# A change to a kernel

A Trainium2 kernel in Tile for eight cores. Each change is traced through the code before it is run; then its result is given, and at the end why.

## The inputs

From the reference program:

~~~python
D_MODEL = 1024
BATCH = 1
SEQ = 1024
DEPTH = 1
ATT_HEADS = 8
ATT_HEAD_DIM = 64
ATT_WIDTH = ATT_HEADS * ATT_HEAD_DIM
Q_BLOCK = 128
FORGET_BIAS_CENTER = 2.0
GM_GROUPS = 4
GM_GROUP_DIM = 128
GM_WIDTH = GM_GROUPS * GM_GROUP_DIM
GM_CHUNK = 128
PEER_HEADS = 8
PEER_KEY_DIM = 256
PEER_HALF = PEER_KEY_DIM // 2
N_KEYS = 128
N_EXPERTS = N_KEYS * N_KEYS
PEER_TOPK = 16
PEER_TOK_BLOCK = 128
IN_COLS = 3 * ATT_WIDTH + ATT_HEADS + 2 * GM_WIDTH + 2 * D_MODEL
SPLIT_POINTS = (ATT_WIDTH, 2 * ATT_WIDTH, 3 * ATT_WIDTH, 3 * ATT_WIDTH + ATT_HEADS,
                3 * ATT_WIDTH + ATT_HEADS + 2 * GM_WIDTH,
                3 * ATT_WIDTH + ATT_HEADS + 2 * GM_WIDTH + D_MODEL)
EPS = 1e-6
kernel_name = "fox_gmlp_peer_adaln_hybrid"
_drawn_inputs = setup_float32
def setup_float32(seed: int = 0) -> dict:
    key = jax.random.key(0)
    ks = jax.random.split(key, 20)
    nrm = jax.random.normal
    L, D = DEPTH, D_MODEL
    return {
        "x": nrm(ks[0], (BATCH, SEQ, D), jnp.float32),
        "c": nrm(ks[1], (BATCH, D), jnp.float32),
        "w_mod": nrm(ks[2], (L, D, 6 * D), jnp.float32) * (0.5 * D ** -0.5),
        "b_mod": nrm(ks[3], (L, 6 * D), jnp.float32) * 0.02,
        "norm1_g": 1.0 + 0.05 * nrm(ks[4], (L, D), jnp.float32),
        "w_in": nrm(ks[5], (L, D, IN_COLS), jnp.float32) * D ** -0.5,
        "b_forget": FORGET_BIAS_CENTER + 0.5 * nrm(ks[6], (L, ATT_HEADS), jnp.float32),
        "ln_v_g": 1.0 + 0.05 * nrm(ks[7], (L, GM_WIDTH), jnp.float32),
        "w_spatial": nrm(ks[8], (L, GM_GROUPS, GM_CHUNK, GM_CHUNK), jnp.float32) * GM_CHUNK ** -0.5,
        "b_spatial": 1.0 + 0.1 * nrm(ks[9], (L, GM_GROUPS, GM_CHUNK), jnp.float32),
        "w_branch_a": nrm(ks[10], (L, ATT_WIDTH, D), jnp.float32) * ATT_WIDTH ** -0.5,
        "w_branch_b": nrm(ks[11], (L, GM_WIDTH, D), jnp.float32) * GM_WIDTH ** -0.5,
        "w_out": nrm(ks[12], (L, D, D), jnp.float32) * D ** -0.5,
        "norm2_g": 1.0 + 0.05 * nrm(ks[13], (L, D), jnp.float32),
        "w_query": nrm(ks[14], (L, D, PEER_HEADS * PEER_KEY_DIM), jnp.float32) * D ** -0.5,
        "sub_keys": nrm(ks[15], (L, PEER_HEADS, 2, N_KEYS, PEER_HALF), jnp.float32) * PEER_HALF ** -0.5,
        "expert_u": nrm(ks[16], (L, N_EXPERTS, D), jnp.float32) * D ** -0.5,
        "expert_v": nrm(ks[17], (L, N_EXPERTS, D), jnp.float32) * PEER_HEADS ** -0.5,
        "final_g": 1.0 + 0.05 * nrm(ks[18], (D,), jnp.float32),
    }
def setup_float32(seed=0):
    import zlib
    import numpy as np
    out = dict(_drawn_inputs(seed))
    spreads = {}
    factors = {'b_mod': 3.358,
     'norm1_g': 4.522,
     'b_forget': 2.716,
     'ln_v_g': 8.0,
     'b_spatial': 4.318,
     'norm2_g': 14.066}
    for name, (base, spread) in spreads.items():
        noise = np.random.default_rng([zlib.crc32(name.encode()), seed]).standard_normal(out[name].shape)
        drawn = base * np.exp(spread * noise) if base else spread * noise
        out[name] = __import__('jax').numpy.asarray(drawn.astype(out[name].dtype))
    for name, factor in factors.items():
        out[name] = (out[name] * factor).astype(out[name].dtype)
    return out
def setup_inputs():
    return {k: jnp.asarray(v).astype(jnp.bfloat16) for k, v in setup_float32(0).items()}
~~~

## The kernel

This version passes the check below. Parts that the changes do not touch are left out, as marked.

~~~python
import numpy as np
import ml_dtypes
import concourse.bass as bass
from concourse import mybir
AF = mybir.ActivationFunctionType
OP = mybir.AluOpType
AX = mybir.AxisListType
F32 = mybir.dt.float32
BF16 = mybir.dt.bfloat16
I32 = mybir.dt.int32
U16 = mybir.dt.uint16
PS = bass.MemoryType.PSUM
GROUPS = [list(range(8))]
EPS = 1e-6
CORES = ("core_a", "core_b", "hbm")
TC = 16
def input_shard_spec():
    return {
        "w_mod": (None, None, CORES),
        "b_mod": (None, CORES),
        "b_forget": (None, CORES),
        "expert_u": (None, CORES, None),
        "expert_v": (None, CORES, None),
    }
def _consts():
    bf = ml_dtypes.bfloat16
    ident = np.eye(128, dtype=np.float32)
    tri = np.triu(np.ones((128, 128), np.float32))
    neg = np.where(np.arange(128)[None, :] > np.arange(128)[:, None], -1e30, 0.0).astype(np.float32)
    mask = np.zeros((112, 8), np.float32)
    for r in range(24):
# ... lines 32 to 34 left out
    iota = np.tile(np.arange(128, dtype=np.int32), (128, 1))
    iob = np.repeat(np.arange(128, dtype=np.float32), TC)[None, :]
    return dict(
        identb=ident.astype(bf), identf=ident, tri=tri, neg=neg.astype(bf), negt=neg.T.astype(bf),
        mask=mask, iota=iota, iob=iob.astype(bf),
    )
def kernel(tc, ins, outs):
    nc = tc.nc
    out = outs[0]
    V, A, T, G, S = nc.vector, nc.scalar, nc.tensor, nc.gpsimd, nc.sync
    KB = 1024
    pid = nc.sync.partition_id()
    cd = {k: nc.inline_tensor(np.ascontiguousarray(v), name="k_" + k) for k, v in _consts().items()}
    with (
        tc.tile_pool(name="m", bufs=1) as m,
        tc.tile_pool(name="sm", bufs=1) as sm,
        tc.tile_pool(name="psum", bufs=1, space=PS) as psum,
    ):
        def at(kb, shape, dt, name, bufs=1):
            return m.tile(shape, dt, name=name, tag=name, offset=int(kb * KB), bufs=bufs)
        def ps1(shape, dt=F32, name="ps1"):
            return psum.tile(shape, dt, name=name, tag="b1", bufs=4)
        def ps2(shape, dt=F32, name="ps2"):
            return psum.tile(shape, dt, name=name, tag="b2", bufs=2)
        identb = sm.tile([128, 128], BF16, name="identb")
        identf = sm.tile([128, 128], F32, name="identf")
        iota = sm.tile([128, 128], I32, name="iota")
        mod_cols = sm.tile([128, 48], F32, name="mod_cols")
        ng = sm.tile([128, 2, 8], BF16, name="ng")
        mhalf = sm.tile([128, 1], F32, name="mhalf")
        epst = sm.tile([128, 1], F32, name="epst")
        c_sb = sm.tile([128, 8], BF16, name="c_sb")
        bfor = sm.tile([128, 1], BF16, name="bfor")
        mask8 = sm.tile([112, 8], F32, name="mask8")
        tiles = (tc, ins, out, nc, pid, cd, at, ps1, ps2, m, sm)
        with tc.manual_schedule():
            _body(*tiles, identb, identf, iota, mod_cols, ng, mhalf, epst, c_sb, bfor, mask8)
def _body(tc, ins, out, nc, pid, cd, at, ps1, ps2, m, sm, identb, identf, iota, mod_cols, ng, mhalf, epst, c_sb, bfor,
          mask8):
    V, A, T, G, S = nc.vector, nc.scalar, nc.tensor, nc.gpsimd, nc.sync
    KB = 1024
    A.preload_act_table_set("natural_log_exp_and_others")
    S.dma_start(out=c_sb[:], in_=ins["c"][0, :].rearrange("(p k) -> p k", p=128))
    w_mod = at(90, [128, 8, 768], BF16, "w_mod")
    wmd = ins["w_mod"][0].rearrange("(p k) m -> p k m", p=128)
    S.dma_start(out=w_mod[:, 0:4], in_=wmd[:, 0:4])
    S.dma_start(out=w_mod[:, 4:8], in_=wmd[:, 4:8])
    b_mod = at(50, [1, 768], BF16, "b_mod")
    S.dma_start(out=b_mod[:], in_=ins["b_mod"][:, :])
    S.dma_start(out=identb[:], in_=cd["identb"][:, :])
    def ring(name):
        return m.tile([128, 1024], BF16, name=name, tag="ring", offset=122 * KB, bufs=8)
    xs = []
    wall = at(146, [128, 8, 577], BF16, "wall")
    w_in = ins["w_in"][0].rearrange("(k p) c -> p k c", p=128)
    def xload(b):
        xt = ring("xt")
        S.dma_start(out=xt[:], in_=ins["x"][0, b * 128:(b + 1) * 128, :])
        xs.append(xt)
    def wload(c0, c1, src):
        S.dma_start(out=wall[:, :, c0:c1], in_=w_in[:, :, bass.ds(src, c1 - c0)])
    for b in range(4):
        xload(b)
    wload(128, 192, pid * 64 + 1024)
    wload(192, 193, pid + 1536)
    wload(0, 64, pid * 64)
    wload(64, 128, pid * 64 + 512)
    for b in range(4, 8):
        xload(b)
    wload(193, 321, pid * 128 + 1544)
    for w, nm in enumerate(("norm1_g", "norm2_g")):
        A.dma_start(out=ng[:, w, :], in_=ins[nm][0, :].rearrange("(k p) -> p k", p=128))
    A.dma_start(out=bfor[:], in_=ins["b_forget"][0:1, 0:1].broadcast_to([128, 1]))
    A.dma_start(out=identf[:], in_=cd["identf"][:, :])
    tri = at(6, [128, 128], F32, "tri")
    neg = at(4, [128, 128], BF16, "neg")
    negt = at(4.25, [128, 128], BF16, "negt")
    lng = at(6.5, [128, 512], BF16, "lng")
    wsp = at(7.5, [128, 4, 128], BF16, "wsp")
    bsp = at(8.5, [128, 4, 128], BF16, "bsp")
    S.dma_start(out=mask8[:], in_=cd["mask"][:, :])
    S.dma_start(out=tri[:], in_=cd["tri"][:, :])
    S.dma_start(out=neg[:], in_=cd["neg"][:, :])
    S.dma_start(out=negt[:], in_=cd["negt"][:, :])
    wload(321, 449, pid * 128 + 2568)
    wload(449, 577, pid * 128 + 3592)
    S.dma_start(out=wsp[:], in_=ins["w_spatial"][0].rearrange("g t s -> t g s"))
    S.dma_start(out=lng[:], in_=ins["ln_v_g"][0:1, :].broadcast_to([128, 512]))
    S.dma_start(out=bsp[:], in_=ins["b_spatial"][0:1].broadcast_to([128, 4, 128]))
    V.memset(mhalf[:], -0.5)
    V.memset(epst[:], EPS)
    qT = at(186.5, [112, 1024], BF16, "qT")
    kT = at(188.5, [112, 1024], BF16, "kT")
    vb = at(199.75, [128, 8, 65], BF16, "vb")
    one = sm.tile([128, 128], F32, name="one")
    lf = sm.tile([128, 9], F32, name="lf")
    cp = sm.tile([128, 88], BF16, name="cp")
    mp = sm.tile([128, 112], BF16, name="mp")
# ... lines 133 to 140 left out
    sc = sm.tile([128, 8], F32, name="sc")
    sil = sm.tile([128, 8], BF16, name="sil")
    A.activation(sc[:], c_sb[:], AF.Exp, scale=-1.0)
    V.tensor_scalar(sc[:], sc[:], 1.0, None, OP.add)
    V.reciprocal(sc[:], sc[:])
    V.tensor_tensor(sil[:], sc[:], c_sb[:], OP.mult)
    mrow = at(52, [1, 768], F32, "mrow")
    pms = [ps1([1, 384], name="pm") for _ in range(2)]
    for k in range(8):
        for j in range(2):
            T.matmul(pms[j][:], sil[:, k:k + 1], w_mod[:, k, j * 384:(j + 1) * 384], start=k == 0, stop=k == 7)
    for j in range(2):
        V.tensor_tensor(mrow[:, j * 384:(j + 1) * 384], pms[j][:], b_mod[:, j * 384:(j + 1) * 384], OP.add)
    mod8 = at(56, [8, 768], F32, "mod8")
    with tc.collective(replica_groups=GROUPS, shared_outs=[mod8[:]], sems=1) as cc:
        inc = cc.remote_dma_broadcast_einops(
            mod8[:], mrow[:], remote_sem=cc.sems[0], repeat="R p f -> S (R p) f")
        cc.wait_inc(cc.sems[0], inc, acquire=[mod8[:]])
    xT = at(74, [128, 8, 1024], BF16, "xT")
    ssq = sm.tile([128, 8], F32, name="ssq")
    rst = sm.tile([128, 8], F32, name="rst")
    a1 = sm.tile([128, 8], F32, name="a1")
    a2 = sm.tile([128, 8], F32, name="a2")
    shb = sm.tile([128, 8, 2], BF16, name="shb")
    wm = at(155.25, [128, 8, 577], BF16, "wm")
    for b in range(8):
        junk = at(190.5, [128, 1024], BF16, "junk")
        A.activation(junk[:], xs[b][:], AF.Square, accum_out=ssq[:, b:b + 1])
        pt = ps1([128, 8, 128], BF16, name="pt")
        for k in range(8):
            T.transpose(pt[:, k, :], xs[b][:, k * 128:(k + 1) * 128], identb[:])
        V.tensor_copy(xT[:, :, b * 128:(b + 1) * 128], pt[:])
    A.activation(rst[:], ssq[:], AF.Ln, scale=1.0 / 1024, bias=epst[:])
    A.activation(rst[:], rst[:], AF.Exp, scale=-0.5)
    pmc = ps1([128, 6, 8], name="pmc")
    for j in range(6):
        T.transpose(pmc[:, j, :], mod8[:, j * 128:(j + 1) * 128], identf[0:8, 0:8])
    V.tensor_copy(mod_cols[:].rearrange("p (r j) -> p j r", j=6), pmc[:])
    V.scalar_tensor_tensor(a1[:], mod_cols[:, 8:16], 1.0, ng[:, 0, :], OP.add, OP.mult)
    V.tensor_copy(shb[:, :, 0], mod_cols[:, 0:8])
    V.tensor_tensor(shb[:, :, 1], mod_cols[:, 0:8], shb[:, :, 0], OP.subtract)
    for k in range(8):
        V.tensor_scalar(wm[:, k, 0:193], wall[:, k, 0:193], a1[:, k:k + 1], None, OP.mult)
    rhl = sm.tile([128, 8, 2], BF16, name="rhl")
    V.tensor_copy(rhl[:, :, 0], rst[:])
    V.tensor_tensor(rhl[:, :, 1], rst[:], rhl[:, :, 0], OP.subtract)
    V.scalar_tensor_tensor(a2[:], mod_cols[:, 32:40], 1.0, ng[:, 1, :], OP.add, OP.mult)
    for k in range(8):
        A.activation(wm[:, k, 193:321], wall[:, k, 193:321], AF.Copy, scale=a1[:, k:k + 1])
    for k in range(8):
        G.tensor_scalar(wm[:, k, 321:577], wall[:, k, 321:577], a1[:, k:k + 1], None, OP.mult)
    keysT = at(0, [128, 16, 128], BF16, "keysT")
    def keys_tr(l8):
        pk = ps1([128, 8, 128], BF16, name="pk")
        for n in range(8):
            T.transpose(pk[:, n, :], kn[:, l8 * 8 + n, :], identb[:])
        A.copy(keysT[:].rearrange("d l (a j) -> d j l a", j=16)[:, l8 * 8:l8 * 8 + 8],
               pk[:].rearrange("d j (l a) -> d j l a", a=8))
    uT = at(10, [128, 8, 2048], BF16, "uT")
    uns = {}
    def uload(e):
        uns[e] = ring("un")
        return S.dma_start(out=uns[e][:], in_=ins["expert_u"][0, e * 128:(e + 1) * 128, :])
    def after(late, early):
        tc.add_manual_dep(late.ins, early.ins.name, mybir.DependencyInfo(
            mybir.DependencyClass.Sync, mybir.DependencyReason.DATA), reason="issue order of loads and exchanges")
    def utr(e, eng, big=False):
        pu = (ps2 if big else ps1)([128, 8, 128], BF16, name="pu")
        for k in range(8):
            T.transpose(pu[:, k, :], uns[e][:, k * 128:(k + 1) * 128], identb[:])
        if eng is A:
            A.copy(uT[:, :, e * 128:(e + 1) * 128], pu[:])
        elif eng is V:
            V.tensor_copy(uT[:, :, e * 128:(e + 1) * 128], pu[:])
        else:
            return pu
    kn = at(98, [128, 16, 128], BF16, "kn")
    S.dma_start(out=kn[:], in_=ins["sub_keys"][0].rearrange("h p (a j) d -> (h p a) j d", j=16))
    for e in range(8):
        uload(e)
    wb = at(138, [128, 4, 1024], BF16, "wb")
    S.dma_start(out=wb[:], in_=ins["w_branch_b"][0].rearrange("(k p) m -> p k m", p=128))
    wa = at(90, [128, 4, 1024], BF16, "wa")
    S.dma_start(out=wa[:], in_=ins["w_branch_a"][0].rearrange("(k p) m -> p k m", p=128))
    x_own = at(180.5, [128, 1024], BF16, "x_own")
    S.dma_start(out=x_own[:], in_=ins["x"][0, bass.ds(pid * 128, 128), :])
    wo = at(106, [128, 8, 1024], BF16, "wo")
    S.dma_start(out=wo[:], in_=ins["w_out"][0].rearrange("(k p) m -> p k m", p=128))
    mdram = nc.dram_tensor("mod_scratch", [8, 768], F32)
    mflat = mdram[:, :].rearrange("r f -> (r f)")
    S.dma_start(out=mdram[:, :], in_=mod8[:])
    g1row = at(176.5, [128, 1024], F32, "g1row")
    S.dma_start(out=g1row[:], in_=mflat[2048:3072].unsqueeze(0).broadcast_to([128, 1024]))
    pbv = ps1([128, 65], name="pbv")
    for k in range(8):
        for w in range(2):
            T.matmul(pbv[:], shb[:, k, w:w + 1].broadcast_to([128, 128]), wall[:, k, 128:193],
                     start=k + w == 0, stop=k + w == 8)
    pbq = ps1([128, 2], name="pbq")
    for k in range(8):
        T.matmul(pbq[:], wall[:, k, 0:128], shb[:, k, :], start=k == 0, stop=k == 7)
    vbias = sm.tile([128, 65], F32, name="vbias")
    biasq = sm.tile([128, 1], F32, name="biasq")
    bias3 = sm.tile([128, 3], F32, name="bias3")
    bq8 = sm.tile([128, 1], F32, name="bq8")
    fbias = sm.tile([128, 1], F32, name="fbias")
    V.tensor_copy(vbias[:], pbv[:])
    V.tensor_tensor(fbias[:], vbias[:, 64:65], bfor[:], OP.add)
    V.tensor_reduce(biasq[:], pbq[:], AX.X, OP.add)
    V.tensor_scalar(bq8[:], biasq[:], 0.125, None, OP.mult)
    pv = ps2([128, 8, 128], name="pv")
    for b in range(8):
        for k in range(8):
            T.matmul(pv[:, b, 0:65], xT[:, k, b * 128:(b + 1) * 128], wm[:, k, 128:193], start=k == 0, stop=k == 7)
    prb = ps2([128, 8, 128], name="prb")
    for b in range(8):
        for w in range(2):
            T.matmul(prb[:, b, :], rhl[:, b, w:w + 1].broadcast_to([128, 128]), identb[:], start=w == 0, stop=w == 1)
    rb = at(182.5, [128, 1024], F32, "rb")
    pqs = []
    def qkmm(h):
        pq = ps1([128, 512], name="pq")
        for k in range(8):
            T.matmul(pq[:], wm[:, k, 0:128], xT[:, k, h * 512:(h + 1) * 512], start=k == 0, stop=k == 7)
        pqs.append(pq)
    qkmm(0)
    vt = at(195, [128, 8, 65], F32, "vt")
    fl = sm.tile([128, 8], F32, name="fl")
    nab = sm.tile([128, 8], F32, name="nab")
    lex = sm.tile([128, 8], F32, name="lex")
# ... lines 271 to 284 left out
    def qk_evac(h):
        hs = slice(h * 512, (h + 1) * 512)
        qk = at(170.5, [128, 512], F32, "qk", bufs=2)
        V.tensor_tensor(qk[:], pqs[h][:], rb[:, hs], OP.mult)
        A.activation(qT[0:64, hs], qk[0:64, :], AF.Identity, scale=0.125, bias=bq8[0:64, :])
        A.activation(kT[0:64, hs], qk[64:128, :], AF.Identity, bias=biasq[64:128, :])
    zs = at(164.5, [128, 8, 128], BF16, "zs")
    zgs = [at(166.5 + 2 * n, [128, 8, 128], BF16, "zg%d" % n) for n in range(2)]
    def zmm(n, h):
        pz = ps1([128, 512], name="pz")
        for k in range(8):
            T.matmul(pz[:], wm[:, k, 193 + n * 128:321 + n * 128], xT[:, k, h * 512:(h + 1) * 512],
                     start=k == 0, stop=k == 7)
        return pz
    zts = {}
    def zcopy(h, pz):
        zts[h] = at(66 + 2 * h, [128, 512], F32, "zt0%d" % h)
        A.copy(zts[h][:], pz[:])
    def zevac(n, h, pz):
        zt = at(70, [128, 512], F32, "zt", bufs=2)
        V.tensor_tensor(zt[:], pz[:], rb[:, h * 512:(h + 1) * 512], OP.mult)
        return A.activation(zgs[n - 1][:, h * 4:(h + 1) * 4, :], zt[:].rearrange("p (b t) -> p b t", b=4), AF.Identity,
                     bias=bias3[:, n:n + 1])
    r1 = sm.tile([128, 8], F32, name="r1")
    r2 = sm.tile([128, 8], F32, name="r2")
# ... lines 310 to 317 left out
    def cumrows(hf):
        ms = slice(4 * hf, 4 * hf + 4)
        V.tensor_tensor(kT[64:88, hf * 512:(hf + 1) * 512].rearrange("p (b k) -> p b k", b=4),
                        pct[64:88, :].unsqueeze(1).broadcast_to([24, 4, 128]),
                        mask8[64:88, ms].unsqueeze(2).broadcast_to([24, 4, 128]), OP.mult)
# ... lines 323 to 331 left out
    mxs = sm.tile([128, 8], F32, name="mxs")
    mres = sm.tile([128, 8], F32, name="mres")
# ... lines 334 to 340 left out
    def smm(i):
        n = (i + 1) * 128
        sp = ps2([128, 1024], name="sp")
        for c0 in range(0, n, 512):
            c1 = min(n, c0 + 512)
            last = c1 == n
            T.matmul(sp[:, c0:c1], qT[0:88, i * 128:n], kT[0:88, c0:c1], start=True, stop=not last)
            if last:
                T.matmul(sp[:, i * 128:n], identb[:], neg[:], start=False, stop=True)
        return sp
    def smx(i, sp):
        V.tensor_reduce(mxs[:, i:i + 1], sp[:, 0:(i + 1) * 128], AX.X, OP.max, negate=True)
    def mparts(hf):
        ms = slice(4 * hf, 4 * hf + 4)
        V.tensor_copy(mp[:, 96 + 4 * hf:100 + 4 * hf], mxs[:, ms])
        V.tensor_tensor(mres[:, ms], mxs[:, ms], mp[:, 96 + 4 * hf:100 + 4 * hf], OP.subtract)
        V.tensor_copy(mp[:, 104 + 4 * hf:108 + 4 * hf], mres[:, ms])
        pmt = ps1([112, 128], BF16, name="pmt")
        T.transpose(pmt[:], mp[:], identb[:])
        return pmt
    def mrows(hf, pmt):
        V.tensor_tensor(qT[96:112, hf * 512:hf * 512 + 512].rearrange("p (b k) -> p b k", b=4),
                        pmt[96:112, :].unsqueeze(1).broadcast_to([16, 4, 128]),
                        mask8[96:112, 4 * hf:4 * hf + 4].unsqueeze(2).broadcast_to([16, 4, 128]), OP.mult)
    def pexp(hf, j):
        q0 = max(j * 128, hf * 512)
        n = hf * 512 + 512 - q0
        st_ = ps1([128, 512], name="st_")
        diag = j >= 4 * hf
        T.matmul(st_[:, 0:n], kT[:, j * 128:(j + 1) * 128], qT[:, q0:q0 + n], start=True, stop=not diag)
        if diag:
            T.matmul(st_[:, 0:128], identb[:], negt[:], start=False, stop=True)
        o = off[hf, j]
        A.activation(pT[:, o:o + n // 128, :], st_[:, 0:n].rearrange("p (b q) -> p b q", q=128), AF.Exp)
    yT = at(151, [128, 1024], BF16, "yT")
    def pvy(hf):
        py = ps1([128, 4, 128], name="py")
        for i in range(4 * hf, 4 * hf + 4):
            for j in range(i + 1):
                T.matmul(py[:, i % 4, 0:65], pT[:, off[hf, j] + i - max(j, 4 * hf), :], vb[:, j, :],
                         start=j == 0, stop=j == i)
        return py
    def yout(hf, py):
        rs = sm.tile([128, 4], F32, name="rs", tag="rs", bufs=2)
        ysc = at(153, [128, 4, 2, 64], BF16, "ysc", bufs=2)
        V.reciprocal(rs[:], py[:, :, 64])
        V.tensor_tensor(ysc[:], py[:, :, 0:64].unsqueeze(2).broadcast_to([128, 4, 2, 64]),
                        rs[:].unsqueeze(2).unsqueeze(3).broadcast_to([128, 4, 2, 64]), OP.mult)
        pyt = ps1([128, 4, 128], BF16, name="pyt")
        for i in range(4):
            T.transpose(pyt[:, i, :], ysc[:, i].rearrange("t w d -> t (w d)"), identb[:])
        return V.tensor_copy(yT[:, hf * 512:(hf + 1) * 512].rearrange("p (b q) -> p b q", b=4), pyt[:])
# ... lines 393 to 438 left out
    def wqload(n):
        w = at(42 + 8 * n, [128, 2, 2048], BF16, "wq%d" % n)
        wqs.append(w)
        return S.dma_start(out=w[:], in_=wqd[:, 2 * n:2 * n + 2])
    wqload(0)
    rv = sm.tile([128, 1], F32, name="rv")
    st = sm.tile([128, 6], F32, name="st")
    mv = sm.tile([128, 2], F32, name="mv")
# ... lines 447 to 450 left out
    with tc.collective(replica_groups=GROUPS, shared_outs=[zr[:], ya[:], zgr[0][:], zgr[1][:]], sems=4) as cc:
        inc1 = cc.remote_dma_broadcast_einops(ya[:], yT[:], remote_sem=cc.sems[1], rearrange=a2a)
        inc0 = cc.remote_dma_broadcast_einops(
            zr[:], zs[:].rearrange("p r t -> p (r t)"), remote_sem=cc.sems[0], rearrange=a2a)
        cc.wait_inc(cc.sems[0], inc0, acquire=[zr[:]])
        zevac(1, 0, zmm(1, 0))
        pw = ps1([128, 4, 128], BF16, name="pw")
# ... lines 458 to 464 left out
        for g in range(4):
            T.transpose(pvv[:, g, :], zr[:, 4 + g, :], identb[:])
        V.bn_stats(st[:], pvv[:].rearrange("p g t -> p (g t)"))
        V.bn_aggr(mv[:], st[:])
        V.tensor_scalar(rv[:], mv[:, 1:2], EPS, None, OP.add)
        G.tensor_tensor(rv[:], rv[:], mhalf[:], OP.pow)
        zevac(2, 0, zmm(2, 0))
        V.tensor_scalar(vl[:], pvv[:].rearrange("p g t -> p (g t)"), mv[:, 0:1], rv[:], OP.subtract, OP.mult)
        V.tensor_tensor(vl2[:], vl[:], lng[:], OP.mult)
        g_done = zevac(2, 1, zmm(2, 1))
        cc.wait_inc(cc.sems[1], inc1, acquire=[ya[:]])
        inc3 = cc.remote_dma_broadcast_einops(
            zgr[1][:], zgs[1][:].rearrange("p r t -> p (r t)"), remote_sem=cc.sems[3], rearrange=a2a)
        cc.wait_inc(cc.sems[2], inc2, acquire=[zgr[0][:]])
        cc.wait_inc(cc.sems[3], inc3, acquire=[zgr[1][:]])
    after(wqload(1), g_done)
    wqload(2)
# ... lines 482 to 485 left out
    for n in range(2):
        A.activation(gts[n][:], zgr[n][:], AF.Tanh, scale=0.5)
    pmx = ps1([128, 4, 128], name="pmx")
    for g in range(4):
        T.matmul(pmx[:, g, :], vl2[:, g * 128:(g + 1) * 128], wsT[:, g, :], start=True, stop=True)
    ybf = at(158.5, [128, 4, 128], F32, "ybf")
    ybT = at(149, [128, 4, 128], BF16, "ybT")
    V.tensor_tensor(ybf[:], pmx[:], bsp[:], OP.add)
    V.tensor_tensor(ybT[:], ybf[:], zr[:, 0:4, :], OP.mult)
    ma = at(186.5, [128, 8, 128], F32, "ma")
    mb = at(182.5, [128, 8, 128], F32, "mb")
    mgT = at(190.5, [128, 8, 128], BF16, "mgT")
    pa = ps2([128, 8, 128], name="pa")
    for n in range(8):
        for k in range(4):
            T.matmul(pa[:, n, :], wa[:, k, n * 128:(n + 1) * 128], yp[:, k, :], start=k == 0, stop=k == 3)
    pb = ps2([128, 8, 128], name="pb")
    for n in range(8):
        for k in range(4):
            T.matmul(pb[:, n, :], wb[:, k, n * 128:(n + 1) * 128], ybT[:, k, :], start=k == 0, stop=k == 3)
    V.scalar_tensor_tensor(ma[:], gts[0][:], 1.0, pa[:], OP.add, OP.mult)
    for n in range(0, 8, 4):
        V.scalar_tensor_tensor(mb[:, n:n + 4], gts[1][:, n:n + 4, :], 1.0, pb[:, n:n + 4], OP.add, OP.mult)
        V.tensor_tensor(mgT[:, n:n + 4], ma[:, n:n + 4], mb[:, n:n + 4], OP.add)
    utr(4, A)
    h2T = at(4, [128, 8, 128], BF16, "h2T")
    x1 = at(6, [128, 1024], F32, "x1")
    ss2 = sm.tile([128, 2], F32, name="ss2")
    rs2 = sm.tile([128, 1], F32, name="rs2")
    t1 = at(192.5, [128, 1024], F32, "t1")
    for h in range(2):
        hs = slice(h * 512, (h + 1) * 512)
        po = ps1([128, 512], name="po")
        for k in range(8):
            T.matmul(po[:], mgT[:, k, :], wo[:, k, hs], start=k == 0, stop=k == 7)
        V.tensor_tensor(t1[:, hs], po[:], g1row[:, hs], OP.mult)
        V.tensor_tensor(x1[:, hs], t1[:, hs], x_own[:, hs], OP.add)
        jk = at(164.5, [128, 512], BF16, "jk")
        A.activation(jk[:], x1[:, hs], AF.Square, accum_out=ss2[:, h:h + 1])
    keys_tr(0)
    keys_tr(1)
    utr(5, A)
    utr(6, A, True)
    for e in range(12, 15):
        uload(e)
    S.dma_start(out=iota[:], in_=cd["iota"][:, :])
    iob = at(186.5, [128, 128, TC], BF16, "iob")
    S.dma_start(out=iob[:].rearrange("p i t -> p (i t)"), in_=cd["iob"][0:1, :].broadcast_to([128, 128 * TC]))
    V.tensor_tensor(rs2[:], ss2[:, 0:1], ss2[:, 1:2], OP.add)
    V.tensor_scalar(rs2[:], rs2[:], 1.0 / 1024, EPS, OP.mult, OP.add)
    G.tensor_tensor(rs2[:], rs2[:], mhalf[:], OP.pow)
    xn2 = at(197, [128, 1024], BF16, "xn2")
    V.tensor_scalar(xn2[:], x1[:], rs2[:], None, OP.mult)
    phs = [ps1([128, 4, 128], BF16, name="ph") for _ in range(2)]
    for k in range(8):
        T.transpose(phs[k // 4][:, k % 4, :], xn2[:, k * 128:(k + 1) * 128], identb[:])
    for k in range(4):
        V.tensor_scalar(h2T[:, k, :], phs[0][:, k, :], a2[:, k:k + 1], mod_cols[:, 24 + k:25 + k], OP.mult, OP.add)
    for k in range(4, 8):
        h2_done = A.activation(h2T[:, k, :], phs[1][:, k - 4, :], AF.Identity, scale=a2[:, k:k + 1],
                               bias=mod_cols[:, 24 + k:25 + k])
    h2all = at(74, [128, 8, 8, 128], BF16, "h2all")
    with tc.collective(replica_groups=GROUPS, shared_outs=[h2all[:]], sems=1) as cc:
        inc = cc.remote_dma_broadcast_einops(
            h2all[:].rearrange("p r k t -> p r (k t)"), h2T[:].rearrange("p k t -> p (k t)"),
            remote_sem=cc.sems[0], repeat="R p f -> S p R f")
        cc.wait_inc(cc.sems[0], inc, acquire=[h2all[:]])
    act = at(90, [128, 16, 8, 128], BF16, "act")
    units = [(e, th) for th in range(2) for e in range(16)]
    def unit(n):
        for e, th in units[:n]:
            pe = ps1([128, 4, 128], name="pe")
            for k in range(8):
                T.matmul(pe[:], uT[:, k, e * 128:(e + 1) * 128], h2all[:, th * 4:(th + 1) * 4, k, :],
                         start=k == 0, stop=k == 7)
            A.activation(act[:, e, th * 4:(th + 1) * 4, :], pe[:], AF.Gelu_apprx_tanh)
        del units[:n]
    top = at(190.5, [128, 16, 16], F32, "top")
    qhl = {}
    def query(l4):
        pq2 = ps1([128, 4, 128], name="pq2")
        for n in range(4):
            l = l4 * 4 + n
            for k in range(8):
                T.matmul(pq2[:, n, :], wqs[k // 2][:, k % 2, l * 128:(l + 1) * 128], h2T[:, k, :], start=k == 0, stop=k == 7)
        qh = at(162.5, [128, 4, 128], BF16, "qh", bufs=4)
        ql = at(166.5, [128, 4, 128], BF16, "ql", bufs=4)
        A.copy(qh[:], pq2[:])
        V.tensor_tensor(ql[:], pq2[:], qh[:], OP.subtract)
        qhl[l4] = qh, ql
    def score(l8):
        sk = at(170.5, [128, 8, 128], F32, "sk", bufs=2)
        psc = ps2([128, 8, 128], name="psc")
        for n in range(8):
            qh, ql = qhl[(l8 * 8 + n) // 4]
            T.matmul(psc[:, n, :], qh[:, n % 4, :], keysT[:, l8 * 8 + n, :], start=True, stop=False)
            T.matmul(psc[:, n, :], ql[:, n % 4, :], keysT[:, l8 * 8 + n, :], start=False, stop=True)
        V.scalar_tensor_tensor(sk[:].bitcast(I32), psc[:].bitcast(I32), -128,
                               iota[:].unsqueeze(1).broadcast_to([128, 8, 128]), OP.bitwise_and, OP.bitwise_or)
        return sk
    def topk(l8, sk):
        ls = range(8)
        for n in ls:
            V.max(top[:, l8 * 8 + n, 0:8], sk[:, n, :])
        for n in ls:
            V.match_replace(sk[:, n, :], top[:, l8 * 8 + n, 0:8], sk[:, n, :], -3e38)
        for n in ls:
            V.max(top[:, l8 * 8 + n, 8:16], sk[:, n, :])
# ... lines 594 to 601 left out
    for n in range(8):
        utr(8 + n, A)
        unit(1)
    top4 = top[:].rearrange("t (h p) a -> t h p a", p=2)
    it = at(191.5, [128, 16, 16], I32, "it")
    it4 = it[:].rearrange("t (h p) a -> t h p a", p=2)
    topi = top[:].bitcast(I32).rearrange("t (h p) a -> t h p a", p=2)
    V.tensor_scalar(it4[:, :, 0, :], topi[:, :, 0, :], 127, 7, OP.bitwise_and, OP.logical_shift_left)
    V.tensor_scalar(it4[:, :, 1, :], topi[:, :, 1, :], 127, None, OP.bitwise_and)
    cand = at(192.5, [128, 8, 50], F32, "cand")
    cidx = at(194.25, [128, 8, 50], I32, "cidx")
    off_ = 0
    for a0, nb in ((0, 16), (1, 8), (2, 5), (3, 4), (4, 3), (5, 2), (6, 2), (7, 2)):
        o = slice(off_, off_ + nb)
        V.tensor_tensor(cand[:, :, o], top4[:, :, 1, 0:nb],
                        top4[:, :, 0, a0:a0 + 1].broadcast_to([128, 8, nb]), OP.add)
        V.tensor_tensor(cidx[:, :, o], it4[:, :, 1, 0:nb],
                        it4[:, :, 0, a0:a0 + 1].broadcast_to([128, 8, nb]), OP.bitwise_or)
        off_ += nb
    o = slice(off_, off_ + 8)
    V.tensor_tensor(cand[:, :, o], top4[:, :, 0, 8:16], top4[:, :, 1, 0:1].broadcast_to([128, 8, 8]), OP.add)
    V.tensor_tensor(cidx[:, :, o], it4[:, :, 0, 8:16], it4[:, :, 1, 0:1].broadcast_to([128, 8, 8]), OP.bitwise_or)
    assert off_ + 8 == 50
    m1 = sm.tile([128, 8, 8], F32, name="m1")
    m2 = sm.tile([128, 8, 8], F32, name="m2")
    tmp = at(196, [128, 8, 50], F32, "tmp")
    ex = at(197.75, [128, 8, 50], F32, "ex")
    for h in range(8):
        V.max(m1[:, h, :], cand[:, h, :])
    V.tensor_tensor(ex[:], cand[:], m1[:, :, 0:1].broadcast_to([128, 8, 50]), OP.subtract)
    A.activation(ex[:], ex[:], AF.Exp)
    for h in range(8):
        V.match_replace(tmp[:, h, :], m1[:, h, :], cand[:, h, :], -3e38)
    for h in range(8):
        V.max(m2[:, h, :], tmp[:, h, :])
    unit(4)
    V.tensor_tensor(tmp[:], cand[:], m2[:, :, 7:8].broadcast_to([128, 8, 50]), OP.is_ge)
    V.tensor_tensor(ex[:], ex[:], tmp[:], OP.mult)
    zz = sm.tile([128, 8], F32, name="zz")
    V.tensor_reduce(zz[:], ex[:], AX.X, OP.add)
    V.reciprocal(zz[:], zz[:])
    key = at(192.5, [128, 8, 50], F32, "key")
    keyh = key[:].bitcast(BF16).rearrange("t h (c two) -> t h c two", two=2)
    keyu = key[:].bitcast(U16).rearrange("t h (c two) -> t h c two", two=2)
    V.tensor_tensor(keyh[:, :, :, 1], ex[:], zz[:].unsqueeze(2).broadcast_to([128, 8, 50]), OP.mult)
    V.tensor_copy(keyu[:, :, :, 0], cidx[:])
    ww = at(190.5, [128, 8, 16], F32, "ww")
# ... lines 649 to 657 left out
    V.tensor_scalar(ij[:, 0, :], wi, 7, 127, OP.logical_shift_right, OP.bitwise_and)
    V.tensor_scalar(ij[:, 1, :], wi, 127, None, OP.bitwise_and)
    V.tensor_copy(sl[:, 0:2, :], ij[:])
    V.tensor_copy(sl[:, 2, :], ww[:].rearrange("t h a -> t (h a)").bitcast(BF16).rearrange(
        "t (s two) -> t s two", two=2)[:, :, 1])
    psl = ps1([128, 3, 128], BF16, name="psl")
    for n in range(3):
        T.transpose(psl[:, n, :], sl[:, n, :], identb[:])
    slT = at(197.75, [128, 3, 128], BF16, "slT")
    V.tensor_copy(slT[:], psl[:])
    unit(1)
    vv0 = at(154, [128, 16, 512], BF16, "vv0")
    vsrc = ins["expert_v"][0].rearrange("(e p) d -> p e d", p=128)
    grecv = at(122, [128, 2, 8, 16, 64], BF16, "grecv")
    gsend = at(42, [128, 2, 128, 64], BF16, "gsend")
    for n in range(4):
        d = S.dma_start(out=vv0[:, n * 4:n * 4 + 4], in_=vsrc[:, n * 4:n * 4 + 4, 0:512])
        if n == 0:
            after(d, h2_done)
    for ch in range(2):
        for t0 in range(0, 64, TC):
            ts = slice(ch * 64 + t0, ch * 64 + t0 + TC)
            ohi = at(170.5, [128, 128, TC], BF16, "ohi", bufs=2)
            ohj = at(178.5, [128, 128, TC], BF16, "ohj", bufs=2)
            V.tensor_tensor(ohj[:], slT[:, 1, ts].unsqueeze(1).broadcast_to([128, 128, TC]), iob[:], OP.is_equal)
            V.tensor_tensor(ohi[:], slT[:, 0, ts].unsqueeze(1).broadcast_to([128, 128, TC]), iob[:], OP.is_equal)
            V.tensor_tensor(ohi[:], ohi[:], slT[:, 2, ts].unsqueeze(1).broadcast_to([128, 128, TC]), OP.mult)
            for t1_ in range(0, TC, 8):
                pgm = ps2([128, 8, 128], name="pgm")
                for t in range(8):
                    T.matmul(pgm[:, t, :], ohj[:, :, t1_ + t], ohi[:, :, t1_ + t], start=True, stop=True)
                A.copy(gsend[:, ch, :, t0 + t1_:t0 + t1_ + 8].rearrange("p i t -> p t i"), pgm[:])
            unit(1 + (t0 // TC) % 2)
        with tc.collective(replica_groups=GROUPS, shared_outs=[grecv[:, ch]], sems=1) as cc:
            inc = cc.remote_dma_broadcast_einops(
                grecv[:, ch].rearrange("p r i t -> p r (i t)"),
                gsend[:, ch].rearrange("p i t -> p (i t)"),
                remote_sem=cc.sems[0], rearrange="R p (S f) -> S p R f")
            cc.wait_inc(cc.sems[0], inc, acquire=[grecv[:, ch]])
    for r in range(8):
        if r == 4:
            unit(99)
        for ch in range(2):
            V.tensor_tensor(act[:, :, r, ch * 64:(ch + 1) * 64], act[:, :, r, ch * 64:(ch + 1) * 64],
                            grecv[:, ch, r], OP.mult)
    vv1 = at(10, [128, 16, 512], BF16, "vv1")
    for n in range(4):
        S.dma_start(out=vv1[:, n * 4:n * 4 + 4], in_=vsrc[:, n * 4:n * 4 + 4, 512:1024])
    g2row = at(170.5, [128, 1024], F32, "g2row")
    fgrow = at(174.5, [128, 1024], BF16, "fgrow")
    t2s = at(178.5, [128, 1024], F32, "t2s")
    yo = at(182.5, [128, 1024], BF16, "yo")
    sqj = at(184.5, [128, 512], BF16, "sqj")
    S.dma_start(out=g2row[:], in_=mflat[5120:6144].unsqueeze(0).broadcast_to([128, 1024]))
    S.dma_start(out=fgrow[:], in_=ins["final_g"][:].unsqueeze(0).broadcast_to([128, 1024]))
    ss3 = sm.tile([128, 3], F32, name="ss3")
    rs3 = sm.tile([128, 1], F32, name="rs3")
    chunks = ((0, 512, 26, 186.5), (512, 384, 34, 194.5), (896, 128, 40, 42))
    recvs = [at(kb, [128, 8, dn], BF16, "recv%d" % c) for c, (d0, dn, _, kb) in enumerate(chunks)]
    reds = [at(kb, [128, dn], F32, "red%d" % c) for c, (dn, kb) in enumerate(((512, 176.5), (384, 44), (128, 46)))]
    def resid(c):
        d0, dn = chunks[c][:2]
        cs = slice(d0, d0 + dn)
        V.tensor_reduce(reds[c][:], recvs[c][:].rearrange("p r d -> p d r"), AX.X, OP.add)
        V.tensor_tensor(t2s[:, cs], reds[c][:], g2row[:, cs], OP.mult)
        V.tensor_tensor(x1[:, cs], x1[:, cs], t2s[:, cs], OP.add)
        A.activation(sqj[:, 0:dn], x1[:, cs], AF.Square, accum_out=ss3[:, c:c + 1])
        V.tensor_tensor(t2s[:, cs], x1[:, cs], fgrow[:, cs], OP.mult)
    with tc.collective(replica_groups=GROUPS, shared_outs=[q[:] for q in recvs], sems=3) as cc:
        for c, (d0, dn, pkb, _) in enumerate(chunks):
            vvd, v0 = (vv0, d0) if d0 < 512 else (vv1, d0 - 512)
            part = at(pkb, [128, 8, dn], BF16, "part%d" % c)
            for r in range(8):
                po2 = ps1([128, dn], name="po2")
                for e in range(16):
                    T.matmul(po2[:], act[:, e, r, :], vvd[:, e, v0:v0 + dn], start=e == 0, stop=e == 15)
                A.copy(part[:, r, :], po2[:])
            inc = cc.remote_dma_broadcast_einops(
                recvs[c][:], part[:].rearrange("p s d -> p (s d)"), remote_sem=cc.sems[c],
                rearrange="R p (S d) -> S p R d")
            cc.wait_inc(cc.sems[c], inc, acquire=[recvs[c][:]])
            if c:
                resid(c - 1)
        resid(2)
    V.tensor_reduce(rs3[:], ss3[:], AX.X, OP.add)
    V.tensor_scalar(rs3[:], rs3[:], 1.0 / 1024, EPS, OP.mult, OP.add)
    G.tensor_tensor(rs3[:], rs3[:], mhalf[:], OP.pow)
    yas = [at(74 + 4 * n, [128, 8, 256], BF16, "yall%d" % n) for n in range(4)]
    V.tensor_scalar(yo[:, 0:256], t2s[:, 0:256], rs3[:], None, OP.mult)
    A.activation(yo[:, 256:512], t2s[:, 256:512], AF.Copy, scale=rs3[:])
    V.tensor_scalar(yo[:, 512:1024], t2s[:, 512:1024], rs3[:], None, OP.mult)
    with tc.collective(replica_groups=GROUPS, shared_outs=[y[:] for y in yas], sems=4) as cc:
        incs = [cc.remote_dma_broadcast_einops(
            yas[n][:], yo[:, n * 256:(n + 1) * 256], remote_sem=cc.sems[n], repeat="R p f -> S p R f")
            for n in range(4)]
        for n in range(4):
            cc.wait_inc(cc.sems[n], incs[n], acquire=[yas[n][:]])
    for n in range(4):
        S.dma_start(out=out[0].rearrange("(r p) d -> p r d", p=128)[:, :, n * 256:(n + 1) * 256], in_=yas[n][:])
~~~

## The check

Each version is built for the chip and then run in the instruction-level simulator with its race detector on. The run must end, and the outputs must be finite and agree with the reference within bounds. A version can fail by a data race, a semaphore race, a deadlock, NaN or inf, wrong values, a read of memory that it has not written, or a refusal by the build. The simulator fills memory that was never written with NaN and refuses most reads of bytes that still belong to an earlier tile. Tile gives a tile its slot at its first write; tiles of one tag take their slots in the order in which the code first writes them, while other ready work may be reordered; a deadlock over slots is found when the kernel is built.

## Change 1, to the kernel above

~~~diff
--- before.py
+++ after.py
@@ -60,7 +60,7 @@
         identf = sm.tile([128, 128], F32, name="identf")
         iota = sm.tile([128, 128], I32, name="iota")
         mod_cols = sm.tile([128, 48], F32, name="mod_cols")
-        ng = sm.tile([128, 2, 8], BF16, name="ng")
+        ng = sm.tile([128, 3, 8], BF16, name="ng")
         mhalf = sm.tile([128, 1], F32, name="mhalf")
         epst = sm.tile([128, 1], F32, name="epst")
         c_sb = sm.tile([128, 8], BF16, name="c_sb")
@@ -82,6 +82,9 @@
     b_mod = at(50, [1, 768], BF16, "b_mod")
     S.dma_start(out=b_mod[:], in_=ins["b_mod"][:, :])
     S.dma_start(out=identb[:], in_=cd["identb"][:, :])
+    ngr = at(59.5, [24, 128], BF16, "ngr")
+    for w, g in enumerate((ins["norm1_g"][0, :], ins["norm2_g"][0, :], ins["final_g"][:])):
+        S.dma_start(out=ngr[w * 8:w * 8 + 8, :], in_=g.rearrange("(k p) -> k p", p=128))
     def ring(name):
         return m.tile([128, 1024], BF16, name=name, tag="ring", offset=122 * KB, bufs=8)
     xs = []
@@ -102,8 +105,6 @@
     for b in range(4, 8):
         xload(b)
     wload(193, 321, pid * 128 + 1544)
-    for w, nm in enumerate(("norm1_g", "norm2_g")):
-        A.dma_start(out=ng[:, w, :], in_=ins[nm][0, :].rearrange("(k p) -> p k", p=128))
     A.dma_start(out=bfor[:], in_=ins["b_forget"][0:1, 0:1].broadcast_to([128, 1]))
     A.dma_start(out=identf[:], in_=cd["identf"][:, :])
     tri = at(6, [128, 128], F32, "tri")
@@ -172,6 +173,9 @@
         V.tensor_copy(xT[:, :, b * 128:(b + 1) * 128], pt[:])
     A.activation(rst[:], ssq[:], AF.Ln, scale=1.0 / 1024, bias=epst[:])
     A.activation(rst[:], rst[:], AF.Exp, scale=-0.5)
+    png = ps1([128, 24], BF16, name="png")
+    T.transpose(png[:], ngr[:], identb[0:24, 0:24])
+    V.tensor_copy(ng[:].rearrange("p w k -> p (w k)"), png[:])
     pmc = ps1([128, 6, 8], name="pmc")
     for j in range(6):
         T.transpose(pmc[:, j, :], mod8[:, j * 128:(j + 1) * 128], identf[0:8, 0:8])
@@ -551,14 +555,14 @@
             remote_sem=cc.sems[0], repeat="R p f -> S p R f")
         cc.wait_inc(cc.sems[0], inc, acquire=[h2all[:]])
     act = at(90, [128, 16, 8, 128], BF16, "act")
-    units = [(e, th) for th in range(2) for e in range(16)]
+    units = [(e, ch) for ch in range(2) for e in range(16)]
     def unit(n):
-        for e, th in units[:n]:
-            pe = ps1([128, 4, 128], name="pe")
+        for e, ch in units[:n]:
+            cs = slice(ch * 64, ch * 64 + 64)
+            pe = ps1([128, 8, 64], name="pe")
             for k in range(8):
-                T.matmul(pe[:], uT[:, k, e * 128:(e + 1) * 128], h2all[:, th * 4:(th + 1) * 4, k, :],
-                         start=k == 0, stop=k == 7)
-            A.activation(act[:, e, th * 4:(th + 1) * 4, :], pe[:], AF.Gelu_apprx_tanh)
+                T.matmul(pe[:], uT[:, k, e * 128:(e + 1) * 128], h2all[:, :, k, cs], start=k == 0, stop=k == 7)
+            A.activation(act[:, e, :, cs], pe[:], AF.Gelu_apprx_tanh)
         del units[:n]
     top = at(190.5, [128, 16, 16], F32, "top")
     qhl = {}
@@ -694,63 +698,103 @@
                 gsend[:, ch].rearrange("p i t -> p (i t)"),
                 remote_sem=cc.sems[0], rearrange="R p (S f) -> S p R f")
             cc.wait_inc(cc.sems[0], inc, acquire=[grecv[:, ch]])
-    for r in range(8):
-        if r == 4:
-            unit(99)
-        for ch in range(2):
-            V.tensor_tensor(act[:, :, r, ch * 64:(ch + 1) * 64], act[:, :, r, ch * 64:(ch + 1) * 64],
-                            grecv[:, ch, r], OP.mult)
+    def gmul(ch):
+        cs = slice(ch * 64, ch * 64 + 64)
+        for e in range(16):
+            V.tensor_tensor(act[:, e, :, cs], act[:, e, :, cs], grecv[:, ch, :, e, :], OP.mult)
+    gmul(0)
+    unit(99)
+    x1h = at(178.5, [128, 1024], BF16, "x1h")
+    x1l = at(180.5, [128, 1024], BF16, "x1l")
+    x1T = at(186.5, [128, 8, 128], F32, "x1T")
+    dfg = at(198.5, [128, 8, 128], BF16, "dfg")
+    A.copy(x1h[:], x1[:])
+    V.tensor_tensor(x1l[:], x1[:], x1h[:], OP.subtract)
+    px = ps2([128, 8, 128], name="px")
+    for k in range(8):
+        T.matmul(px[:, k, :], x1h[:, k * 128:(k + 1) * 128], identb[:], start=True, stop=False)
+        T.matmul(px[:, k, :], x1l[:, k * 128:(k + 1) * 128], identb[:], start=False, stop=True)
+    A.copy(x1T[:], px[:])
+    V.tensor_tensor(dfg[:], identb[:].unsqueeze(1).broadcast_to([128, 8, 128]),
+                    ng[:, 2, :].unsqueeze(2).broadcast_to([128, 8, 128]), OP.mult)
+    gmul(1)
     vv1 = at(10, [128, 16, 512], BF16, "vv1")
     for n in range(4):
         S.dma_start(out=vv1[:, n * 4:n * 4 + 4], in_=vsrc[:, n * 4:n * 4 + 4, 512:1024])
-    g2row = at(170.5, [128, 1024], F32, "g2row")
-    fgrow = at(174.5, [128, 1024], BF16, "fgrow")
-    t2s = at(178.5, [128, 1024], F32, "t2s")
-    yo = at(182.5, [128, 1024], BF16, "yo")
-    sqj = at(184.5, [128, 512], BF16, "sqj")
-    S.dma_start(out=g2row[:], in_=mflat[5120:6144].unsqueeze(0).broadcast_to([128, 1024]))
-    S.dma_start(out=fgrow[:], in_=ins["final_g"][:].unsqueeze(0).broadcast_to([128, 1024]))
-    ss3 = sm.tile([128, 3], F32, name="ss3")
-    rs3 = sm.tile([128, 1], F32, name="rs3")
-    chunks = ((0, 512, 26, 186.5), (512, 384, 34, 194.5), (896, 128, 40, 42))
-    recvs = [at(kb, [128, 8, dn], BF16, "recv%d" % c) for c, (d0, dn, _, kb) in enumerate(chunks)]
-    reds = [at(kb, [128, dn], F32, "red%d" % c) for c, (dn, kb) in enumerate(((512, 176.5), (384, 44), (128, 46)))]
+    chunks = ((0, 64, 170.5, 42, 190.5), (64, 40, 181.5, 50, 192.5), (104, 24, 178.5, 55, 194))
+    outv = out[0].rearrange("(r p) d -> p r d", p=128)
+    x2s, recvs = {}, {}
+    def vmm(c, ks):
+        t0, tn, pkb = chunks[c][:3]
+        if 0 in ks:
+            parts[c] = at(pkb, [128, 8, 8, tn], BF16, "part%d" % c)
+        for k in ks:
+            vvd, k0 = (vv0, k * 128) if k < 4 else (vv1, k * 128 - 512)
+            po2 = ps1([128, 8, tn], name="po2")
+            for e in range(16):
+                T.matmul(po2[:], vvd[:, e, k0:k0 + 128], act[:, e, :, t0:t0 + tn], start=e == 0, stop=e == 15)
+            A.activation(parts[c][:, :, k, :], po2[:], AF.Copy, scale=mod_cols[:, 40 + k:41 + k])
+    def vsend(c):
+        t0, tn, _, rkb, _ = chunks[c]
+        recvs[c] = at(rkb, [128, 8, 8, tn], BF16, "recv%d" % c)
+        with tc.collective(replica_groups=GROUPS, shared_outs=[recvs[c][:]], sems=1) as cc:
+            inc = cc.remote_dma_broadcast_einops(
+                recvs[c][:].rearrange("p r k t -> p r (k t)"), parts[c][:].rearrange("p s k t -> p (s k t)"),
+                remote_sem=cc.sems[0], rearrange="R p (S f) -> S p R f")
+            cc.wait_inc(cc.sems[0], inc, acquire=[recvs[c][:]])
     def resid(c):
-        d0, dn = chunks[c][:2]
-        cs = slice(d0, d0 + dn)
-        V.tensor_reduce(reds[c][:], recvs[c][:].rearrange("p r d -> p d r"), AX.X, OP.add)
-        V.tensor_tensor(t2s[:, cs], reds[c][:], g2row[:, cs], OP.mult)
-        V.tensor_tensor(x1[:, cs], x1[:, cs], t2s[:, cs], OP.add)
-        A.activation(sqj[:, 0:dn], x1[:, cs], AF.Square, accum_out=ss3[:, c:c + 1])
-        V.tensor_tensor(t2s[:, cs], x1[:, cs], fgrow[:, cs], OP.mult)
-    with tc.collective(replica_groups=GROUPS, shared_outs=[q[:] for q in recvs], sems=3) as cc:
-        for c, (d0, dn, pkb, _) in enumerate(chunks):
-            vvd, v0 = (vv0, d0) if d0 < 512 else (vv1, d0 - 512)
-            part = at(pkb, [128, 8, dn], BF16, "part%d" % c)
+        t0, tn, _, _, kb = chunks[c]
+        ts = slice(t0, t0 + tn)
+        x2 = at(kb, [128, 8, tn], F32, "x2_%d" % c)
+        x2b = at((6, 7, 7.75)[c], [128, 8, tn], BF16, "x2b%d" % c)
+        sq = at((8.25, 9.25, 194.75)[c], [128, 8, tn], BF16, "sq%d" % c)
+        if c < 2:
+            V.tensor_reduce(x2[:], recvs[c][:].rearrange("p r k t -> p k t r"), AX.X, OP.add)
+            V.tensor_tensor(x2[:], x2[:], x1T[:, :, ts], OP.add)
+        else:
+            pr = ps1([128, 8, tn], name="pr")
             for r in range(8):
-                po2 = ps1([128, dn], name="po2")
-                for e in range(16):
-                    T.matmul(po2[:], act[:, e, r, :], vvd[:, e, v0:v0 + dn], start=e == 0, stop=e == 15)
-                A.copy(part[:, r, :], po2[:])
+                T.matmul(pr[:], identb[:], recvs[c][:, r], start=r == 0, stop=r == 7)
+            V.tensor_tensor(x2[:], pr[:], x1T[:, :, ts], OP.add)
+        A.copy(x2b[:], x2[:])
+        V.tensor_tensor(sq[:], x2[:], x2[:], OP.mult)
+        x2s[c] = x2b, sq
+    def final(c):
+        t0, tn = chunks[c][:2]
+        x2b, sq = x2s[c]
+        yo = at(2 * c, [128, 1024], BF16, "yo%d" % c)
+        yall = at((74, 58, 26)[c], [128, 8, 1024], BF16, "yall%d" % c)
+        rs3 = sm.tile([128, 1], F32, name="rs3", tag="rs3", bufs=2)
+        pss = ps1([128, 1], name="pss")
+        for k in range(8):
+            T.matmul(pss[0:tn], sq[:, k, :], oneb[:], start=k == 0, stop=k == 7)
+        pyo = ps2([128, 8, 128], name="pyo")
+        for k in range(8):
+            T.matmul(pyo[0:tn, k, :], x2b[:, k, :], dfg[:, k, :], start=True, stop=True)
+        V.tensor_scalar(rs3[0:tn], pss[0:tn], 1.0 / 1024, EPS, OP.mult, OP.add)
+        G.tensor_tensor(rs3[0:tn], rs3[0:tn], mhalf[0:tn], OP.pow)
+        pyf = pyo[:].rearrange("p k d -> p (k d)")
+        V.tensor_scalar(yo[0:tn, 0:512], pyf[0:tn, 0:512], rs3[0:tn], None, OP.mult)
+        A.activation(yo[0:tn, 512:1024], pyf[0:tn, 512:1024], AF.Copy, scale=rs3[0:tn])
+        with tc.collective(replica_groups=GROUPS, shared_outs=[yall[0:tn]], sems=1) as cc:
             inc = cc.remote_dma_broadcast_einops(
-                recvs[c][:], part[:].rearrange("p s d -> p (s d)"), remote_sem=cc.sems[c],
-                rearrange="R p (S d) -> S p R d")
-            cc.wait_inc(cc.sems[c], inc, acquire=[recvs[c][:]])
-            if c:
-                resid(c - 1)
-        resid(2)
-    V.tensor_reduce(rs3[:], ss3[:], AX.X, OP.add)
-    V.tensor_scalar(rs3[:], rs3[:], 1.0 / 1024, EPS, OP.mult, OP.add)
-    G.tensor_tensor(rs3[:], rs3[:], mhalf[:], OP.pow)
-    yas = [at(74 + 4 * n, [128, 8, 256], BF16, "yall%d" % n) for n in range(4)]
-    V.tensor_scalar(yo[:, 0:256], t2s[:, 0:256], rs3[:], None, OP.mult)
-    A.activation(yo[:, 256:512], t2s[:, 256:512], AF.Copy, scale=rs3[:])
-    V.tensor_scalar(yo[:, 512:1024], t2s[:, 512:1024], rs3[:], None, OP.mult)
-    with tc.collective(replica_groups=GROUPS, shared_outs=[y[:] for y in yas], sems=4) as cc:
-        incs = [cc.remote_dma_broadcast_einops(
-            yas[n][:], yo[:, n * 256:(n + 1) * 256], remote_sem=cc.sems[n], repeat="R p f -> S p R f")
-            for n in range(4)]
-        for n in range(4):
-            cc.wait_inc(cc.sems[n], incs[n], acquire=[yas[n][:]])
-    for n in range(4):
-        S.dma_start(out=out[0].rearrange("(r p) d -> p r d", p=128)[:, :, n * 256:(n + 1) * 256], in_=yas[n][:])
+                yall[0:tn], yo[0:tn], remote_sem=cc.sems[0], repeat="R p f -> S p R f")
+            cc.wait_inc(cc.sems[0], inc, acquire=[yall[0:tn]])
+        S.dma_start(out=outv[t0:t0 + tn], in_=yall[0:tn])
+    parts = {}
+    oneb = sm.tile([128, 1], BF16, name="oneb")
+    V.memset(oneb[:], 1.0)
+    vmm(0, range(8))
+    vsend(0)
+    vmm(1, range(4))
+    resid(0)
+    final(0)
+    vmm(1, range(4, 8))
+    vsend(1)
+    vmm(2, range(7))
+    resid(1)
+    final(1)
+    vmm(2, (7,))
+    vsend(2)
+    resid(2)
+    final(2)
~~~

### Trace

1. Hunks in order.
- `ng` grows to [128, 3, 8].
- New `ngr` [24,128] at 59.5 KB, three SP loads; two ACT loads of `ng` go.
- New `png` (tag b1), a transpose and a V copy into `ng`.
- `units` runs over (e, ch); `pe` becomes [128,8,64].
- The tail is rewritten: `gmul`, `x1h`, `x1l`, `x1T`, `dfg`, `px` (b2), token chunks 64/40/24, `part`, `recv`, `x2`, `x2b`, `sq`, `yo`, `yall`, `pr` and `pss` (b1), `pyo` (b2), `oneb`, `rs3` with two slots, and six one-semaphore collectives. `g2row`, `fgrow`, `t2s`, `ss3`, `reds` go.

2. Does `ng` hold the same values as before? Rows w*8..w*8+7 of `ngr` take `"(k p) -> k p"`, so row w*8+k, column p holds g[k*128+p]. `T.transpose(png[:], ngr[:], identb[0:24, 0:24])` gives [128,24], and the copy to `"p w k -> p (w k)"` sets ng[p,w,k]. Readers are `a1`, `a2` and `dfg`, all after the copy in V's program. 24 bf16 outputs are an even, unit-step run, which the Trainium skill says a 2-byte transpose needs. The values match.

3. Does `ngr` collide? It takes 256 B, 59.5 to 59.75. `mod8` is 56 to 59, `mrow` 52 to 55; `wq2` (58 to 66) is loaded much later, after the transpose. Lines 133 to 140 and other omitted lines may place tiles here; they are not seen.

4. Unit loop. `h2all` is [128, r, k, t], so `h2all[:, :, k, cs]` is [128,8,64]: 512 columns, 2 KiB, one bank. `act[:, e, :, cs]` has the same shape. Trip 0 is (0,0), trip 15 (15,0), trip 16 (0,1), trip 31 (15,1). The e order within the first sixteen is unchanged, so each `uT` block is ready as before.

5. Does `gmul(0)` run before all ch 0 units are issued? The printed calls give 8+4+1 = 13, then 1+2+1+2 = 6 for each exchange chunk, so 25 at least. The first sixteen are therefore done; `unit(99)` finishes ch 1 before `gmul(1)`. `grecv[:, ch, :, e, :]` is [r, t], 8 by 64, matching `act[:, e, :, cs]`. Each half is multiplied exactly once.

6. Transposed residual. `x1h` at 178.5 to 180.5 and `x1l` at 180.5 to 182.5 lie over `ohj` slots, whose last matmul readers come earlier. `px[:, k, :]` = x1h-block transposed plus the x1l part; each pair opens with start=True and closes before the next opens in that bank, so the cleared bits hurt no open group. `x1T` 186.5 to 190.5 covers `iob`, last read by the ch 1 compares. `dfg` 198.5 to 200.5 begins where `slT` (768 B from 197.75) ends, and is below the old top, `vb` ending at about 200.77. Its product is ident times g[k*128+p], the diagonal wanted.

7. Does `vv1` overwrite live `uT`? 10 to 26 is inside `uT` 10 to 42, whose last readers are in `unit(99)`, written above the loads. The order is right.

8. `vmm`, chunk 0, k=0: stationary `vv0[:, e, 0:128]`, moving `act[:, e, :, 0:64]`, output [d, 8, 64] in one bank. k=4 uses `vv1` column 0, k=7 column 384. Scale `mod_cols[:, 40 + k]`: `mod_cols` column r*6+j is modulation chunk of 128, and 5120/128 = 40, the old `g2row`. Partition is d, so the per-partition scale is the gate. Chunk 1 spans 64 to 104 and chunk 2 104 to 128, after `gmul(1)`.

9. Bytes. part0 is 8 KB, 170.5 to 178.5; part1 5 KB, 181.5 to 186.5; part2 3 KB, 178.5 to 181.5. recv0 42 to 50, recv1 50 to 55, recv2 55 to 58, over `gsend`. x2: 190.5 to 192.5, 192.5 to 193.75, 194 to 194.75; sq2 starts at 194.75. x2b: 6 to 7, 7 to 7.625, 7.75 to 8.125; sq0 8.25 to 9.25, sq1 to 9.875, below `vv1`. No two of these live tiles overlap. `x1` (6 to 10) is last read by `x1h` and `x1l` before x2b0. part1 touches `x1l`'s end, read by `px` earlier on PE, so no slot cycle arises.

10. `yo` 0 to 6 covers `keysT` and `h2T`, both finished. yall0 74 to 90 covers `h2all`, done at `unit(99)`; yall1 58 to 74 is old `gsend`, clear of recv2; yall2 26 to 42 is old `uT`, clear of `vv1`. Good.

11. Exchange indexing. `"p (s k t)"` with `R p (S f) -> S p R f` sends block s to its token owner, landing at `recv[:, R]` as (k t). The reduction over r in `"p r k t -> p k t r"` then sums expert shards. For chunk 2, `identb` matmuls over r, 8*24 = 192 columns, do the same in one group.

12. Could a peer write land in a `gsend` still being sent? Each collective lists the receiver in `shared_outs` and acquires it through `wait_inc`, the form the `grecv` exchange uses. Printed order is identical on all cores: send 0, final 0, send 1, final 1, send 2, final 2. PE stalls in `final(0)` for recv0, but what peers need for that was issued earlier. No cross-core cycle follows. How the builder treats 40 or 24 partitions is not visible; the increment comes back as `inc`, not a hand constant.

13. `final`. `pss[0:tn]` = sq transposed times ones, [tn,1]; `oneb` is memset first. `pyo[0:tn, k, :]` = x2b transposed times the diagonal, eight closed single-matmul groups over two banks. V reads columns 0:512 (first bank), ACT 512:1024 (second); no shared bank. Pool's pow touches only SBUF. `rs3` has two slots and the third waits for final 0's readers, already ahead.

14. Legality and coverage. V's `pr` + `x1T` has one PSUM input. All partial `[0:tn]` operands start at partition 0. Only `yall[0:tn]` is written and only that is stored; `outv[t0:t0+tn]` covers rows r*128+t, t from 0 to 127 once. Reductions go to fp32. bf16 rounding of `x2b` and `sq` is of the size of the output's own.

15. Space in `sm`: `ng` grows 16 B, `oneb` and a second `rs3` add a few words, `ss3` goes. The growth is tens of bytes; omitted tiles prevent an exact total.

16. Nothing found fails. The riskiest access is the remote write of part-filled `yall[0:tn]` with 40 and 24 partitions; `acquire=[yall[0:tn]]` followed by the store of exactly that slice closes it. The forecast is a pass, with remaining doubt over the builder's view of those shapes and over omitted tiles near 59.5 KB.

Verdict before the run: it passes the check (chance of passing: 77 in 100).

### Result

The version passed the check.

## Why change 1 passed

A near version deadlocked:

~~~text
concourse.bass_interp.DeadlockException: Deadlock detected!
Tile part1_2303 (needed by I-2321, InstActivation from kernel.py::736) is waiting for a slot of tag 'part1' (without tag= or offset=, a tile's tag is its name) of pool 'm' (bufs=1); live tiles on the bytes of that tag's free slots: x1T_2107.
Tile pss_2386 (needed by I-2387, InstMatmult from kernel.py::770) is waiting for a slot of tag 'b1' of pool 'psum' (bufs=4); all of that tag's slots are held by po2_2304, po2_2322, po2_2340, po2_2358.
If the tiles on a line above must be live at the same time, raise bufs= for their tag or give some of them another tag.
[cut]
~~~

From that version to this one:

~~~diff
--- before.py
+++ after.py
@@ -722,5 +722,5 @@
     for n in range(4):
         S.dma_start(out=vv1[:, n * 4:n * 4 + 4], in_=vsrc[:, n * 4:n * 4 + 4, 512:1024])
-    chunks = ((0, 64, 170.5, 42, 190.5), (64, 40, 182.5, 50, 192.5), (104, 24, 178.5, 55, 194))
+    chunks = ((0, 64, 170.5, 42, 190.5), (64, 40, 181.5, 50, 192.5), (104, 24, 178.5, 55, 194))
     outv = out[0].rearrange("(r p) d -> p r d", p=128)
     x2s, recvs = {}, {}
@@ -747,6 +747,6 @@
         ts = slice(t0, t0 + tn)
         x2 = at(kb, [128, 8, tn], F32, "x2_%d" % c)
-        x2b = at(kb + 6, [128, 8, tn], BF16, "x2b%d" % c)
-        sq = at(kb + 4, [128, 8, tn], BF16, "sq%d" % c)
+        x2b = at((6, 7, 7.75)[c], [128, 8, tn], BF16, "x2b%d" % c)
+        sq = at((8.25, 9.25, 194.75)[c], [128, 8, tn], BF16, "sq%d" % c)
         if c < 2:
             V.tensor_reduce(x2[:], recvs[c][:].rearrange("p r k t -> p k t r"), AX.X, OP.add)
~~~

The easiest place to break was the packing of `part1` below `x1T`. `part1` is [128, 8, 8, 40] in BF16, 5,120 bytes or exactly 5 KB. At 181.5 it ends at 186.5, the byte where `x1T` begins. `x1T` stays live to `resid(2)`.

The near version put `part1` at 182.5, so it ran to 187.5 and took 1 KB of `x1T`. `vmm(1, range(4))` writes `part1` before `resid(0)`, so its first write needs `x1T` released. That release needs `resid(2)`, which is issued behind those writes. The message names the pair: `part1_2303` waits, `x1T_2107` is live. The copies into `part1` cannot run, so four `po2` tiles hold tag `b1`, and `pss_2386` waits too.

The second hunk removes a like cycle. With `kb + 6`, `x2b1` sat at 198.5, on `dfg` (198.5 to 200.5), which `final(2)` still reads. That cycle is not named in the printed part of the message and was not run alone.

The deciding rule, from the task's statement and the message: a tile gets its slot at its first write, and waits while a live tile holds those bytes. The build found the near version's cycle, so no outputs were compared.

On a chip. No chip run of this version is shown, and a pass in the simulator leaves that open.

The trace in hindsight. The forecast was right. Step 9 decided it: `part1` "181.5 to 186.5", together with step 6's `x1T` "186.5 to 190.5", gives touching but disjoint bytes. Step 9 did not name that boundary or how long `x1T` lives, and step 16 ranked `yall[0:tn]` as riskiest instead. Step 12 leaned on the form of the `grecv` exchange, and steps 3 and 15 on left-out lines. The pass settles for the simulator that the 40- and 24-partition exchanges build and run, and that `ngr` at 59.5 makes no deadlock over slots.

To carry over. When a rewritten tail packs tiles by hand-set offsets, compute each tile's end in bytes and compare it with every tile written earlier and still to be read after its first write. An overlap with such a tile released only by later work in the same chain is a deadlock when the kernel is built.
